# A change to a kernel

A Trainium2 kernel in raw Bass. Each change is traced through the code before it is run; then its result is given, and at the end why.

## The inputs

From the reference program:

~~~python
D_MODEL = 1024
BATCH = 1
SEQ = 512
DEPTH = 1
CHUNK = 64
Q_BLOCK = 128
EPS = 1e-6
POOL_WIDTH = D_MODEL // 4
POOL_WINDOWS = (2, 4, 8, 16)
POOL_GROUPS = len(POOL_WINDOWS)
POOL_GROUP = POOL_WIDTH // POOL_GROUPS
GLA_WIDTH = D_MODEL // 4
GLA_HEADS = 4
GLA_HEAD_DIM = GLA_WIDTH // GLA_HEADS
GLA_GATE_RANK = 16
GLA_TAU = 16.0
FOX_WIDTH = D_MODEL - POOL_WIDTH - GLA_WIDTH
FOX_HEAD_DIM = 64
FOX_HEADS = FOX_WIDTH // FOX_HEAD_DIM
D_FF = ((-(-8 * D_MODEL // 3)) + 255) // 256 * 256
IN_SIZES = (POOL_WIDTH,
            GLA_WIDTH, GLA_WIDTH, GLA_WIDTH, GLA_WIDTH,
            GLA_GATE_RANK,
            FOX_WIDTH, FOX_WIDTH, FOX_WIDTH,
            FOX_HEADS)
IN_WIDTH = sum(IN_SIZES)
MLA_HEADS = 8
MLA_NOPE = 64
MLA_ROPE = 32
MLA_V = 64
MLA_Q_RANK = 384
MLA_KV_RANK = 256
ROPE_BASE = 10000.0
MLA_WIDTH = MLA_HEADS * MLA_V
DSA_HEADS = 8
DSA_HEAD_DIM = 64
DSA_WIDTH = DSA_HEADS * DSA_HEAD_DIM
IDX_HEADS = 8
IDX_DIM = 32
TOPK_MAX = 256
REL_BUCKETS = 32
def setup_inputs(seed=0):
    out = dict(first_inputs(seed))
    for name, value in second_inputs(seed + 1).items():
        if name != "x":
            out[name + "_2"] = value
    return out
def setup_inputs(seed=0):
    import zlib
    import numpy as np
    out = dict(_drawn_inputs(seed))
    spreads = {}
    factors = {'ln1': 3.177,
     'b_a': 3.667,
     'gla_gn': 7.651,
     'ln2': 3.874,
     'norm_g_2': 4.293,
     'g_q_lat_2': 8.0,
     'g_kv_lat_2': 8.0}
    for name, (base, spread) in spreads.items():
        noise = np.random.default_rng([zlib.crc32(name.encode()), seed]).standard_normal(out[name].shape)
        drawn = base * np.exp(spread * noise) if base else spread * noise
        out[name] = __import__('jax').numpy.asarray(drawn.astype(out[name].dtype))
    for name, factor in factors.items():
        out[name] = (out[name] * factor).astype(out[name].dtype)
    return out
~~~

## The kernel

This version passes the check below. Parts that the changes do not touch are left out, as marked.

~~~python
from contextlib import ExitStack
import numpy as np
import concourse.bass as bass
from concourse import mybir
from concourse.alu_op_type import AluOpType as ALU
F32 = mybir.dt.float32
F32R = mybir.dt.float32r
BF16 = mybir.dt.bfloat16
ACT = mybir.ActivationFunctionType
AX = mybir.AxisListType.X
D = 1024
T = 512
# ... lines 13 to 21 stand in the diff
BIG = 1.0e30
GONE = -3.0e38
REL = 640
NST, NW = 3, 4
RANKS = 3
LN_EXP = "natural_log_exp_and_others"
OFF = {1: 0, 2: 256, 3: 640}
O_POOL, O_GQ, O_GK, O_GV, O_GG, O_GA = 0, 256, 512, 768, 1024, 1280
O_FQ, O_FK, O_FV, O_FF = 1296, 1808, 2320, 2832
P_QL, P_CKV, P_KR, P_ZA = 0, 384, 640, 672
P_QB, P_KB, P_VB, P_ZB = 1184, 1696, 2208, 2720
P_QI, P_KI, P_WI, P_GA, P_GB = 3232, 3488, 3520, 3528, 4552
VEC = {}
_at = 0
for _name, _n in (("ln1", 8), ("ln2", 8), ("ln_f", 8), ("norm_g_2", 8), ("final_g_2", 8),
                  ("pool_scale", 2), ("b_a", 2), ("gla_gn", 2), ("g_q_lat_2", 3),
                  ("g_kv_lat_2", 2), ("b_f", 1)):
    VEC[_name] = (_at, _n)
    _at += _n
NVEC = _at
class Signal:
    def __init__(self, sem, by=1):
        self.sem, self.by, self.n, self.total, self.value = sem, by, 0, 0, {}
    def tick(self, *names):
        self.n += self.by
        for name in names:
            self.value[name] = self.n
        return self.sem, self.by
    def __call__(self, name=None):
        return self, name
    def start_over(self):
        self.total, self.n = self.n, 0
class Queue:
    def __init__(self, e, counting=False):
        self.e, self.counting, self.passed = e, counting, {}
    def wait_ge(self, *points):
        if self.counting:
            return
        need = {}
        for point in points:
            if point is None:
                continue
            signal, name = point
            value = signal.total if name is None else signal.value[name]
            if value > max(self.passed.get(id(signal), 0), need.get(id(signal), (0, 0))[1]):
                need[id(signal)] = signal, value
        for key, (signal, value) in need.items():
            self.passed[key] = value
            self.e.wait_ge(signal.sem, value)
# ... lines 71 to 90 left out
def weave(main, side, per):
# ... lines 92 to 94 left out
    for n, _ in enumerate(main):
        due += rates[min(n, len(rates) - 1)]
        while live and due >= 1:
            due -= 1
            got = next(side, "end")
# ... lines 100 to 110 left out
def cols(c0, n=128):
    return tuple(range(c0, c0 + n))
# ... lines 113 to 119 left out
def build(nc, wall, xT, vecs, wa, wp, relb, cf, cph, coh, cb, scratch, outT):
    plan = []
    ctx = ExitStack()
    with ctx:
        KB = 1024
        place = {"at": 16896}
        def at(name, shape, dt, off):
            return nc.alloc_sbuf_tensor_at(name, shape, dt, offset=off)
        def fixed(name, shape, dt=F32):
            size = int(np.prod(shape[1:])) * (2 if dt == BF16 else 4)
            t = at(name, shape, dt, place["at"])
            place["at"] += (size + 31) // 32 * 32
            return t
        X = fixed("X", [128, NK, T])
        HH = fixed("HH", [128, NK, T], F32R)
        HL = fixed("HL", [128, NK, T], F32R)
# ... lines 136 to 139 left out
        RT_at = place["at"]
        RT = fixed("RT", [128, T])
        bias_2 = at("bias_2", [128, 384], F32, RT_at)
        f_rows = at("f_rows", [24, T], F32, RT_at)
# ... lines 144 to 149 left out
        Rf_at = place["at"]
        Rf = fixed("Rf", [128, T])
        rtok = fixed("rtok", [128, 24])
        SS = at("SS", [128, 6, 512], F32, place["at"])
        acc0 = fixed("acc0", [128, T])
        acc1_at = place["at"]
        acc = [acc0, fixed("acc1", [128, T])]
        sq_at = [place["at"], place["at"] + 4 * T]
        sqb = [fixed("sq0", [128, T]), fixed("sq1", [128, T])]
        tmp_at = place["at"]
        tmpb = [fixed("tmp0", [128, T]), fixed("tmp1", [128, T])]
        tmp_r = [at(f"tmp{i}_r", [128, T], F32R, tmp_at + 4 * T * i) for i in range(2)]
# ... lines 162 to 165 left out
        w_sm = at("w_sm", [128, NK, 32], F32, acc1_at + KB)
        rbs = fixed("rbs", [32, 8])
        wa_sb = at("wa_sb", [128, 256], F32, Rf_at)
        wp_sb = at("wp_sb", [128, 2, 128], F32, Rf_at + KB)
        gmask = at("gmask", [128, 128], F32, acc1_at)
        gones = at("gones", [128, 128], F32, acc1_at + 512)
        R = (place["at"] + 511) // 512 * 512
        assert R + 94 * KB <= 229368, R + 94 * KB - 229368
        def sub(name, shape, dt, off):
            return at(name, shape, dt, R + int(off * KB))
# ... lines 176 to 213 left out
        NB = ("A11", "A12", "A22", "s1", "s2", "s3", "s4")
# ... lines 215 to 217 left out
        GA = sub("GA", [128, 6, 2, T], F32R, 70)
# ... lines 219 to 221 left out
        c_p, c_u2 = at("c_p", [128, 256], F32, Rf_at), at("c_u2", [128, 256], F32, Rf_at + KB)
        c_u3 = at("c_u3", [128, 256], F32, RT_at)
# ... lines 224 to 237 left out
        sq0, sq1 = (at(f"sq{i}_late", [128, T], F32R, o) for i, o in enumerate(sq_at))
# ... lines 239 to 279 left out
        w_hi, w_low_v, w_low_g = signal("w_hi"), signal("w_low_v"), signal("w_low_g")
        fill = signal("fill")
        hi, low = signal("hi"), signal("low")
        square, square_v, total_v, total_g = signal("square"), signal("square_v"), signal("total_v"), signal("total_g")
        dense, sums = signal("dense"), signal("sums")
# ... lines 285 to 297 left out
        gate_up, gate_up_g, merge = signal("gate_up"), signal("gate_up_g"), signal("merge")
        norm2_v, norm2_g, norm2_a = signal("norm2_v"), signal("norm2_g"), signal("norm2_a")
# ... lines 300 to 315 left out
        slots = {"next": 0, "user": [None] * (2 * NW)}
        NUP = NU - 2 * (NPAIR - OLD_PAIRS)
        block_at, managed, line_up = {}, set(), []
        count = {"tile": 0, "split": 0, "unit": 0}
        now = {"low": w_low_v, "due": 0.0, "per": 0.0, "product": None, "ahead": NST}
# ... lines 321 to 325 left out
        def slot(n, user):
            if slots["next"] % (2 * NW) + n > 2 * NW:
                slots["next"] += 1
            at_s = slots["next"] % (2 * NW)
            slots["next"] += n
# ... lines 331 to 333 left out
        def split():
            u = count["split"]
            if u < NUP:
                count["split"] += 1
                unit_low[u] = now["low"] if now["low"] != "dma" else w_low_d[u % NW]
                line_until(("unit", u))
                do("split", u=u, ahead=now["ahead"], before=before_of[u])
# ... lines 341 to 344 left out
                return
            while item not in block_at and (item[0] != "unit" or item[1] not in unit_at):
                got = line_up.pop(0)
                if got[0] == "unit":
                    unit_at[got[1]], before_of[got[1]] = slot(2, got)
                else:
                    block_at[got] = slot(1, ("block", got))
        def tile(what):
            t = count["tile"]
            count["tile"] += 1
            plan.append(what)
            while count["split"] <= min(t // UT + 2, NUP - 1) and count["split"] not in managed:
                split()
            return t
        def step_behind():
            for work in (first, behind):
                while work:
                    got = next(work[0], "end")
                    if got == "end":
                        work.pop(0)
                    elif got == "not yet":
                        break
                    else:
                        return
        def go_behind():
            now["due"] = now["due"] + now["per"] if first or behind else 0.0
            while now["due"] >= 1 and (first or behind):
                now["due"] -= 1
                step_behind()
        HALVES = {"h1": (HH, HL), "h2": (HH, HL), "h3": (HH, HL), "mix": (MH, ML), "lk": (LKH, LKL), "lq": (LQH, LQL),
# ... lines 375 to 383 stand in the diff
            c = max(c for c in range(5) if CHUNKS[c] <= j)
            return f"gu{c}", j - CHUNKS[c]
        def product(name, mat, k0, column, x, n, out, x0=0, ring=None):
            ring = ring or d_ring
            i, b, free = ring.take()
            part = []
            for k in range(n):
                while (x, x0 + k) not in known:
                    yield "not yet"
                part.append((tile((mat, k0 + k, column)), k))
                if k % 2 == 1 or k == n - 1:
                    do("mm", name=name, tiles=part, n=n, x=x, x0=x0, b=b, free=free)
                    part = []
                    if k < n - 1:
                        go_behind()
                        yield
            now["product"] = name
            ring.give(i, out(b))
            yield
        def even():
            if count["tile"] % 2:
                t = tile((None, 0, ()))
                if t % UT == UT - 1:
                    unit_end[t // UT] = now["product"]
        def product_tok(name, mat, column, x, out):
            even()
            tiles = []
            for k in range(NK):
                tiles.append((tile((mat, k, column[:128])), k))
                tile((mat, k, column[128:]))
            for tb in range(4):
# ... lines 415 to 421 left out
                now["product"] = (name, tb)
# ... lines 423 to 451 left out
        for c in range(NK):
            do("halve_x", c=c)
            known.add(("h1", c))
            if c < 2:
                do("split_first", half=c)
                if c == 0:
                    unit_low[0], count["split"] = w_low_v, 1
                    unit_at[0], _ = slot(2, ("unit", 0))
            elif c in (2, 4):
                split()
# ... lines 462 to 542 left out
        def gla_pairs():
            first, second = gla_pair(0), gla_pair(1)
            for step in range(4):
                next(first)
# ... lines 547 to 550 left out
            for _ in range(3):
                next(first)
                yield
            for _ in first:
                next(second)
# ... lines 556 to 576 left out
        def pool_out():
            for j in range(2):
# ... lines 579 to 582 left out
                tmp_ring.give(m, low(("mix", j)))
# ... lines 584 to 588 left out
        def attention(pairs, p_ring, pt_ring):
# ... lines 590 to 613 left out
            def step_d():
                s = to_d.pop(0)
                if s["a"] == "fox":
                    do("take_y", t1=None, free1=None, **{n: s[n] for n in ("u", "a", "p_no", "y", "z")})
                    y_ring.give(s["y_i"], low((s["to"], s["to_n"])))
                else:
# ... lines 620 to 622 left out
                    tmp_ring.give(j, low((s["to"], s["to_n"])))
# ... lines 624 to 709 left out
        next(gen)
# ... lines 711 to 720 left out
        def beside_gla():
            yield from product("gk1", "w_in", 0, cols(O_GK + 128), "h1", NK, scaled("gk1", g_k[:, 1, :], 1.0, norm=n1))
            yield from gla_query(1)
            now["low"] = w_low_g
# ... lines 725 to 729 left out
        now["per"] = 1.0
# ... lines 731 to 747 left out
        def wo_rest(m):
            def out(b):
                do("add_x", name=("wo", m, 1), m=m, b=b)
                add_square(("n2", m), total_v, X[:, m, :], None, out_v(("wo", m, 1)))
                halve_next("h2", m, dense(hold_h1))
# ... lines 753 to 757 left out
        def fox_side():
# ... lines 759 to 769 left out
            now["low"] = w_low_v
        now["per"] = 2.0
# ... lines 772 to 776 left out
        now["per"] = 0.0
# ... lines 778 to 787 left out
        def gate_out(j):
            def out(b):
                do("ffn_gate", jj=j, b=b)
                return out_v(("gate", j))
            return out
        def up_out(j):
            def out(b):
                do("ffn_up", jj=j, b=b)
                known.add(chunk_of(j))
                return out_v(("up", j))
            return out
        def halves_normed():
# ... lines 800 to 802 left out
            for what in ("s1", "s3", "s2", "s4"):
                do("norm2", what=what)
                yield
            for name in ("A11", "s1", "A22", "s2", "s4", "A12", "s3"):
                do("norm2", what="halves", name=name)
                yield
        def make(g, name):
            line_until((g, name))
            do("w_block", g=g, name=name, before=block_at[g, name][1])
            follower = {"B22": "T1", "T2": "T3"}.get(name)
            if follower:
                do("b_add", g=g, name=follower, after=name)
        def seven(g, name, x, b, start, *waits):
            do("mm_seven", g=g, name=name, x=x, b=b, start=start, waits=waits)
        def corner_of(g, name, b, p):
            do("corner", g=g, name=name, b=b, p=p)
        open_of = {}
        def group_at(g, period, at):
            if not OLD_PAIRS <= g < NPAIR:
                return
            o = open_of.setdefault(g, {})
            x = (period, at)
            if x == (-2, 6):
                do("b_load", g=g, name="B22")
            elif x == (-1, 0):
                do("b_load", g=g, name="B11")
            elif x == (-1, 2):
                make(g, "B22")
            elif x == (-1, 3):
                do("b_load", g=g, name="B21")
            elif x == (-1, 4):
                make(g, "B11")
# ... lines 835 to 845 stand in the diff
                make(g, "B21")
                seven(g, "T1", "s1", o["z"][:, 256:512], True)
            elif x == (0, 4):
                seven(g, "T2", "s2", o["y"][:, 0:256], False, partial((g, "p")))
            elif x == (0, 5):
                do("partial", g=g, name="u2", b=o["y"], dst=c_u2)
                make(g, "T4")
                o["wi"], o["w"], free = t_ring.take()
                seven(g, "B21", "A12", o["w"][:, 0:256], True, free)
            elif x == (0, 6):
                make(g, "T3")
                corner_of(g, "C11", o["w"], c_p)
                t_ring.give(o["wi"], corner((g, "C11")))
            elif x == (1, 0):
                seven(g, "T3", "s3", o["y"][:, 0:256], False, partial((g, "u2")))
            elif x == (1, 1):
                do("partial", g=g, name="u3", b=o["y"], dst=c_u3)
                y_ring.give(o["yi"], partial((g, "u3")))
                corner_of(g, "C22", o["z"], c_u3)
            elif x == (1, 2):
                seven(g, "T4", "A22", o["z"][:, 256:512], False, corner((g, "C22")))
            elif x == (1, 3):
                corner_of(g, "C21", o["z"], c_u2)
                s_ring.give(o["zi"], corner((g, "C21")))
# ... lines 870 to 884 stand in the diff
                do("add_x", name=("down", m, 4), m=m, b=b)
                i, sq, free = sq_ring.take()
                do("square_wide", m=m, s=sq, free=free)
                sq_ring.give(i, total_g(("n3", m)))
                add_square(("n3f", m), total_g, X[:, m, :], None, out_v(("down", m, 4)))
                halve_next("h3", m, dense(("down", 7, 3)))
                return out_v(("down", m, 4))
            return out
        nh = halves_normed()
        def down(c):
            n = CHUNKS[c + 1] - CHUNKS[c]
            for m in range(8):
                yield from product(("down", m, c), "w_down", CHUNKS[c], cols(128 * m), f"gu{c}", n,
                                   down_rest(m) if c == 4 else add_x(("down", m, c), m))
        assert count["tile"] % UT == 0
        at_unit = count["tile"] // UT + 2 * OLD_PAIRS
        unit_of = {OLD_PAIRS + n: at_unit + i for i, n in enumerate(WITH_UNIT)}
        managed.update(at_unit + i for i in range(len(WITH_UNIT) + 1))
        line_up.append((OLD_PAIRS, "B11"))
        for g in range(OLD_PAIRS, NPAIR + 1):
            for of, name in ((g - 1, "T3"), (g, "B22"), (g - 1, "T4"), (g, "T1"), (g, "T2"), (g, "B21"), (g + 1, "B11")):
                if OLD_PAIRS <= of < NPAIR:
                    line_up.append((of, name))
                if g == NPAIR and name == "T3":
# ... lines 909 to 915 stand in the diff
            up_gen = product(("up", j), "w_gu", 0, cols(DFF + j * 128), "h2", NK, up_out(j))
            if j == 0:
                for _ in range(3):
                    next(gate_gen)
                ffn_norm(lambda: (next(up_gen), next(up_gen)))
                next(up_gen)
                left -= 6
                nh = halves_normed()
            for gen in (gate_gen, up_gen):
                for _ in gen:
                    left -= 1
                    if left == 7:
# ... lines 928 to 943 stand in the diff
                step(g, 8)
                next(downs)
                next(downs)
                next(downs)
            else:
                step(g, 7)
                step(g, 8)
        last = NPAIR - 1
        assert not line_up, line_up
        group_at(last, 1, 0)
        next(downs)
        group_at(last, 1, 1)
        group_at(last, 1, 2)
        next(downs)
# ... lines 958 to 973 stand in the diff
            norm("n3f", acc[0], total_g(("n3f", 7)), Rf, D)
            token_norm("n3t", "n3", Rb, 0)
        n3 = norm_a("n3")
        do("rel_in")
        e_ring = Ring([bank[6], bank[7], bank[0], bank[1]])
        e_ring.free = y_ring.free + d_ring.free
        later = []
        def put_off(name, out):
            def late(b):
                later.append(lambda: out(b))
                return out_v(name)
            return late
        run(product("is", "w_in_2", 0, cols(P_KI, 32) + cols(P_WI, 8) + (-1,) * 24 + cols(P_KR, 32)
                    + cols(P_KR + 16, 16) + cols(P_KR, 16), "h3", NK,
                    put_off("is", scaled("is", i_s[:, :], 1.0, norm=n3)), ring=e_ring))
        gen = product("qi0", "w_in_2", 0, cols(P_QI), "h3", NK,
                      put_off("qi0", scaled("qi0", i_q[:, 0, :], 32.0 ** -0.5, norm=n3)), ring=e_ring)
        next(gen)
        norm3()
        run(gen)
        run(product("qi1", "w_in_2", 0, cols(P_QI + 128), "h3", NK,
                    put_off("qi1", scaled("qi1", i_q[:, 1, :], 32.0 ** -0.5, norm=n3)), ring=e_ring))
        for out in later:
            out()
        y_ring.free, d_ring.free = e_ring.free[0:2], e_ring.free[2:4]
        d_ring.n = y_ring.n = 0
        def bias_rows():
            for c in range(2):
                i, b, free = t_ring.take()
                do("bias_row", c=c, b=b, free=free)
# ... lines 1004 to 1013 left out
        now["per"] = 0.0
# ... lines 1015 to 1032 left out
        def lat_out(c, x, name, line):
            def out(b):
# ... lines 1035 to 1039 left out
                def low_part():
                    do("latent_low", c=c, x=x, t=t)
                    tmp_ring.give(m, low((x, c)))
# ... lines 1043 to 1131 left out
        now["low"] = w_low_g
        side = chain(latents(), mla_v(), mla_products(0))
        for _ in range(9):
            next(side)
# ... lines 1136 to 1150 left out
        def dsa_v():
            for c2 in range(2):
                def out(b, tb, c2=c2):
                    do("out_tok", name=f"bv{c2}", tb=tb, dst=b_v[:, tb, c2 * 256:c2 * 256 + 256], b=b,
                       scale=rtok[:, tb:tb + 1], norm=norm_v("n3t"), free=[dense("uq7")])
# ... lines 1156 to 1268 left out
        now["per"] = 0.0
        now["ahead"] = NST - 1
        side = mla_side()
        for _ in range(3):
            next(side)
# ... lines 1274 to 1278 left out
        now["low"] = w_low_v
        gt_ring, mt_ring = Ring(g_late), Ring(zb)
        for m in range(8):
# ... lines 1282 to 1286 left out
            mt_ring.give(q[0], low(("mg", m)))
# ... lines 1288 to 1301 left out
        last = [d_ring.take() for _ in range(2)]
        norms = [t_ring.take() for _ in range(2)]
        squares = [sq_ring.take() for _ in range(2)]
        do("last_mm", h=0, tiles=tiles, b=last[0][1], free=last[0][2])
        do("last_sums", b=[n[1] for n in norms], free=[n[2] for n in norms])
        do("last_add", h=0, b=last[0][1], sq=squares[0][1], free=squares[0][2])
        do("weigh", m=6)
        do("last_mm", h=1, tiles=tiles[:4], b=last[1][1], free=last[1][2])
        do("last_sum", h=0, b=norms[0][1], sq=squares[0][1])
        do("last_mm", h=1, tiles=tiles[4:], b=last[1][1], free=None)
        do("last_scale", h=0, ms=[0], b=norms[0][1])
        do("last_scale_g", h=0, ms=[4, 5, 6])
        do("last_add", h=1, b=last[1][1], sq=squares[1][1], free=squares[1][2])
# ... lines 1315 to 1328 left out
        for g in range(OLD_PAIRS, NPAIR):
# ... lines 1330 to 1332 left out
        def used(user):
# ... lines 1334 to 1336 left out
            return product_end(u) if kind == "block" else dense(unit_end.get(u, ("unit", u)))
        def partial_free(g, name):
            if g == OLD_PAIRS:
                return []
            return [corner((g - 1, {"p": "C11", "u2": "C21", "u3": "C22"}[name]))]
        def wall_block(g, name):
            u, c = {"B11": (0, 0), "B22": (0, 512), "B12": (1, 0), "B21": (1, 512)}[name]
            return wall[NUP + 2 * (g - OLD_PAIRS) + u, :, c:c + 512]
        def place_of(g, name):
            return {"B11": 2, "T3": 2, "B21": 4}.get(name, 0) + g % 2
# ... lines 1347 to 1354 left out
        def sync_program(q):
            e = q.e
            loads = [1]
            def load(u):
                while loads[0] <= min(u, NUP - 1):
                    n = loads[0]
                    loads[0] += 1
                    if n >= NST:
                        back = n - NST
                        q.wait_ge(w_hi(back) if unit_low[back] is w_low_d[back % NW] else split_low(back))
                    e.dma_start(WS[:, n % NST, :], wall[n]).then_inc(*w_in[n % NST].tick(n))
            for kind, s in steps:
# ... lines 1367 to 1386 left out
                elif kind == "b_load":
                    g, name = s["g"], s["name"]
                    i = place_of(g, name)
                    if g - 2 < OLD_PAIRS:
# ... lines 1391 to 1396 left out
                elif kind == "split" or kind == "split_first" and s["half"]:
                    load(s.get("u", 0) + s.get("ahead", NST))
# ... lines 1399 to 1432 left out
                elif kind == "rel_in":
                    q.wait_ge(dense(("down", 7, 4)))
# ... lines 1435 to 1463 left out
                elif kind == "bias_in":
# ... lines 1465 to 1467 left out
                    q.wait_ge(s["free"], copies_out[hd](), dense("uq7"))
# ... lines 1469 to 1474 left out
        def tensor_program(q):
# ... lines 1476 to 1481 left out
            for kind, s in steps:
# ... lines 1483 to 1486 left out
                elif kind == "mm":
                    b, n = s["b"], s["n"]
                    for t, k in s["tiles"]:
# ... lines 1490 to 1492 left out
                        q.wait_ge(s["free"] if k == 0 else None, split_low(t // UT), low((s["x"], at_k)))
# ... lines 1494 to 1497 left out
                        if ends:
                            m.then_inc(*dense.tick(*ends))
                elif kind == "mm_seven":
# ... lines 1501 to 1503 left out
                    q.wait_ge(*s["waits"], block_low((g, name)), low(("n2", s["x"])))
# ... lines 1505 to 1511 left out
                elif kind == "mm_firsts":
                    k = s["k"]
                    for t, b in zip(s["tiles"], s["b"]):
                        q.wait_ge(hi(("h1", k)), w_hi("first" if t < 4 else t // UT))
                        e.matmul(b[:, :], weights(t)[0], HH[:, k, :], start=k == 0, stop=False)
                    for t, b in zip(s["tiles"], s["b"]):
                        q.wait_ge(low(("h1", k)))
                        e.matmul(b[:, :], weights(t)[0], HL[:, k, :], start=False, stop=False)
                    for name, t, b in zip(s["names"], s["tiles"], s["b"]):
                        q.wait_ge(w_low_v("first") if t < 4 else split_low(t // UT))
                        m = e.matmul(b[:, :], weights(t)[1], HH[:, k, :], start=False, stop=k == NK - 1)
                        ends = unit_ends([t], 1) + ([name] if k == NK - 1 else [])
                        if ends:
                            m.then_inc(*dense.tick(*ends))
                elif kind == "mm_ranks":
# ... lines 1527 to 1530 left out
                    m.then_inc(*dense.tick("sm", ("unit", RANKS)))
# ... lines 1532 to 1534 left out
                elif kind == "mm_tok":
                    xh, xl = HALVES[s["x"]]
                    b, cs = s["b"], slice(s["tb"] * 128, s["tb"] * 128 + 128)
                    for t, k in s["tiles"]:
                        wh, wl = weights(t, 256)
                        q.wait_ge(s["free"] if k == 0 else None, split_low(t // UT), low((s["x"], k)))
# ... lines 1541 to 1543 left out
                        if k == NK - 1:
                            ends = unit_ends([t0 for t0, _ in s["every"]], 2) if s["tb"] == 3 else []
                            m.then_inc(*dense.tick((s["name"], s["tb"]), *ends))
                elif kind == "mm_av":
                    cs = slice(s["tb"] * 128, s["tb"] * 128 + 128)
                    for t, c2, k in s["tiles"]:
                        wh, wl = weights(t, 256)
                        b = s["b"][:, 256 * c2:256 * c2 + 256]
                        q.wait_ge(s["free"], split_low(t // UT), low(("lk", k)))
# ... lines 1553 to 1556 left out
                    m.then_inc(*dense.tick(("av", s["tb"]), *ends))
# ... lines 1558 to 1676 left out
                elif kind == "last_mm":
                    cs, b = halves[s["h"]], s["b"][:, 0:256]
                    for t, k in s["tiles"]:
                        wh, wl = weights(t)
                        q.wait_ge(s["free"] if k == 0 else None, split_low(t // UT), low(("mg", k)))
# ... lines 1682 to 1687 left out
                        if ends:
                            m.then_inc(*dense.tick(*ends))
# ... lines 1690 to 1697 left out
        def scalar_program(q):
            e = q.e
            for kind, s in steps:
# ... lines 1701 to 1703 left out
                elif kind == "split" and s["u"] != RANKS:
# ... lines 1705 to 1715 left out
                elif kind == "halve_x":
                    c = s["c"]
                    q.wait_ge(x_in[c](), vecs_in())
                    e.activation(HH[:, c, :], X[:, c, :], ACT.Copy, scale=vec("ln1", c)).then_inc(*hi.tick(("h1", c)))
# ... lines 1720 to 1726 left out
                elif kind == "norm":
                    name, r = s["name"], s["r"]
                    q.wait_ge(sums(name), fill("eps"), corner((NPAIR - 1, "C21")) if name == "n3" else None)
# ... lines 1730 to 1736 left out
                elif kind == "out_tok":
                    q.wait_ge(dense((s["name"], s["tb"])), s["norm"], *(s["free"] or []))
# ... lines 1739 to 1777 left out
                elif kind == "gla_qe":
                    q.wait_ge(gla_v(("last", s["hp"])))
# ... lines 1780 to 1837 left out
                elif kind == "halve_next":
                    m = s["m"]
                    scale = vec("ln2", m) if s["what"] == "h2" else rtok[:, 8 + m:9 + m]
                    x_name = ("wo", m, 1) if s["what"] == "h2" else ("down", m, 4)
                    q.wait_ge(out_v(x_name), s["free"], None if s["what"] == "h2" else norm_v("gain"))
                    e.activation(HH[:, m, :], X[:, m, :], ACT.Copy, scale=scale).then_inc(*hi.tick((s["what"], m)))
                elif kind == "w_block":
                    g, name = s["g"], s["name"]
                    at_s, i = block_at[g, name][0], place_of(g, name)
                    ready = block_in[i] if name[0] == "B" else block_sum[i] if name in ("T1", "T3") else block_add
                    q.wait_ge(ready((g, name)), *(used(x) for x in s["before"]))
                    e.activation(block_of(WH, at_s), SS[:, i, :], ACT.Copy).then_inc(*block_hi.tick((g, name)))
                elif kind == "partial":
                    g, name = s["g"], s["name"]
                    q.wait_ge(product_end((g, {"p": "B11", "u2": "T2", "u3": "T3"}[name])),
                              *partial_free(g, name))
                    e.activation(s["dst"][:, :], s["b"][:, 0:256], ACT.Copy, scale=-1.0 if name == "u3" else 1.0).then_inc(
                        *partial.tick((g, name)))
                elif kind == "norm2" and s["what"] == "halves":
                    name = s["name"]
                    if name[0] == "A":
                        q.wait_ge(norm2_v(("n", 3 if name == "A11" else 7)))
                    else:
                        q.wait_ge(norm2_v(name) if name in ("s1", "s2") else norm2_g(name))
                    e.activation(NH[name][0][:, :, :].rearrange("p a n -> p (a n)"),
                                 NF[:, NF_at[name]:NF_at[name] + 1024], ACT.Copy,
                                 scale=-1.0 if name == "A22" else 1.0).then_inc(*norm2_a.tick(name))
                elif kind == "ffn_gate":
                    jj = s["jj"]
                    q.wait_ge(out_v(("gate", jj)), silu(("ffn", jj - 2)) if jj >= 2 else None)
                    e.activation(fs[jj % 2][:, :], fg[jj % 2][:, :], ACT.Tanh).then_inc(*tanh.tick(("ffn", jj)))
                elif kind == "seven_tanh":
                    g = s["g"]
                    q.wait_ge(corner((g, "C21")), silu(("ffn", g - 2)))
                    e.activation(fs[g % 2][:, :], fg[g % 2][:, :], ACT.Tanh, scale=0.5).then_inc(*tanh.tick(("ffn", g)))
# ... lines 1873 to 1883 stand in the diff
                    q.wait_ge(row_p(c))
                    e.activation(brow[:, 320 * c:320 * c + 320], s["b"][0:8, 0:320], ACT.Copy).then_inc(*row_a.tick(c))
                elif kind == "bstack_high":
                    i, hl, what, st = s["i"], s["hl"], s["what"], b_st[min(s["p"], 2)]
                    hd, r = 2 * s["p"] + hl, slice(64 * hl, 64 * hl + 64)
                    q.wait_ge(out_v(f"{what}b{s['p']}"), s["free"], dense("uq7"))
                    if what == "q":
                        e.activation(b_s1[i][r, :], st[0][r, :], ACT.Copy).then_inc(*bstack_a.tick((what, hd)))
                    else:
                        e.activation(b_m1[i][r, :], st[1][r, :], ACT.Copy).then_inc(*bstack_a.tick((what, hd)))
                elif kind == "index_keys":
                    q.wait_ge(out_v("is"))
                    e.activation(i_kk[0:32, :], i_s[0:32, :], ACT.Copy).then_inc(*istack_a.tick("k"))
                    e.activation(i_kk[32:64, :], i_s[0:32, :], ACT.Copy).then_inc(*istack_a.tick("k2"))
                elif kind == "index_stack":
                    j = s["j"]
                    q.wait_ge(out_v(f"qi{j}"))
                    e.activation(i_qh[:, j, :], i_q[:, j, :], ACT.Copy).then_inc(*istack_a.tick(("q", j)))
                elif kind == "index_weights":
                    q.wait_ge(idx_p("w"))
                    e.activation(wi[:, :, :].rearrange("p a b -> p (a b)"), s["b"][:, 0:32], ACT.Copy,
                                 scale=8.0 ** -0.5).then_inc(*idx_a.tick("w"))
                elif kind == "index":
                    n, key = 128 * (s["i"] + 1), (s["i"], s["hd"])
                    q.wait_ge(idx_p(key), s["free_t"])
                    e.activation(s["t"][:, 0:n], s["b"][:, 0:n], ACT.Relu).then_inc(*idx_a.tick(key))
                elif kind == "latent_high":
                    c, x = s["c"], s["x"]
                    q.wait_ge(out_v(s["name"]))
                    e.activation(HALVES[x][0][:, c, :], s["t"][:, :], ACT.Copy,
# ... lines 1914 to 1946 left out
        def vector_program(q):
            e = q.e
            for kind, s in steps:
                if kind == "split":
                    u = s["u"]
                    if u == RANKS:
# ... lines 1953 to 1955 left out
                        e.tensor_tensor(w_sm[:, :, :], staged, ln1, ALU.mult).then_inc(*w_low_v.tick(u))
                    elif unit_low[u] is w_low_v:
                        q.wait_ge(w_hi(u))
                        e.tensor_tensor(unit_span(WL, u), WS[:, u % NST, :], f32(unit_span(WH, u)),
                                        ALU.subtract).then_inc(*w_low_v.tick(u))
                elif kind == "split_first":
                    cs = slice(512 * s["half"], 512 * s["half"] + 512)
                    q.wait_ge(w_hi(0 if s["half"] else "first"))
                    e.tensor_tensor(WL[:, 0, cs], WS[:, 0, cs], f32(WH[:, 0, cs]), ALU.subtract).then_inc(
                        *w_low_v.tick(0 if s["half"] else "first"))
                elif kind == "halve_x":
                    c = s["c"]
                    q.wait_ge(hi(("h1", c)))
                    e.scalar_tensor_tensor(HL[:, c, :], X[:, c, :], vec("ln1", c), f32(HH[:, c, :]), ALU.mult,
                                           ALU.subtract).then_inc(*low.tick(("h1", c)))
# ... lines 1971 to 1990 left out
                elif kind == "square_wide":
                    m = s["m"]
                    q.wait_ge(out_v(("down", m, 4)), norm_v("wide"), s["free"])
                    e.scalar_tensor_tensor(s["s"][:, :], X[:, m, :], rtok[:, 16 + m:17 + m], X[:, m, :], ALU.mult,
                                           ALU.mult).then_inc(*square_v.tick(m))
                elif kind == "scaled":
                    q.wait_ge(dense(s["name"]), s["norm"], *(s["free"] or []))
# ... lines 1998 to 2062 left out
                elif kind == "gla_qe":
# ... lines 2064 to 2068 left out
                    e.tensor_tensor(s["t4"][:, :].rearrange("p (n c) -> p n c", c=64),
                                    bc[:, :, 63:64].broadcast_to([128, 8, 64]), bc, ALU.subtract).then_inc(
                        *gla_v.tick(("last", hp)))
# ... lines 2072 to 2110 left out
                elif kind == "gla_out":
# ... lines 2112 to 2116 left out
                    e.tensor_tensor(ML[:, 2 + hp, :], o, f32(MH[:, 2 + hp, :]), ALU.subtract).then_inc(
                        *low.tick(("mix", 2 + hp)))
# ... lines 2119 to 2129 left out
                elif kind == "pool_out":
                    j = s["j"]
                    q.wait_ge(hi(("mix", j)), rows_in())
                    e.tensor_tensor(ML[:, j, :], s["t1"][:, :], f32(MH[:, j, :]), ALU.subtract).then_inc(
                        *low.tick(("mix", j)))
# ... lines 2135 to 2157 left out
                elif kind == "take_y":
                    p, t1 = s["p_no"], s["t1"]
                    if s["a"] == "fox":
                        q.wait_ge(hi(("mix", 4 + p)))
                        e.tensor_tensor(ML[:, 4 + p, :], s["y"][:, :], f32(MH[:, 4 + p, :]), ALU.subtract).then_inc(
                            *low.tick(("mix", 4 + p)))
                    else:
# ... lines 2165 to 2168 left out
                        e.tensor_tensor(to_l[:, p, :], t1[:, :], f32(to_h[:, p, :]), ALU.subtract).then_inc(
                            *low.tick(key))
                elif kind == "add_x":
                    m = s["m"]
                    q.wait_ge(dense(s["name"]), last_v(("x", m)) if s["name"][0] == "out" else None)
                    e.tensor_tensor(X[:, m, :], X[:, m, :], s["b"][:, :], ALU.add).then_inc(*out_v.tick(s["name"]))
                elif kind == "halve_next":
# ... lines 2176 to 2178 left out
                    e.scalar_tensor_tensor(HL[:, m, :], X[:, m, :], scale, f32(HH[:, m, :]), ALU.mult,
                                           ALU.subtract).then_inc(*low.tick((s["what"], m)))
                elif kind == "w_block":
                    g, name = s["g"], s["name"]
                    at_s, i = block_at[g, name][0], place_of(g, name)
                    if name in ("T2", "T4"):
                        term, prior = {"T2": ("B11", "T1"), "T4": ("B21", "T2")}[name]
# ... lines 2186 to 2191 left out
                elif kind == "corner":
                    g, name, b = s["g"], s["name"], s["b"]
                    if name == "C11":
                        q.wait_ge(product_end((g, "B21")), partial((g, "p")),
                                  gate_up(g - 2) if g - 2 >= OLD_PAIRS else gate_up_g(g - 2))
# ... lines 2197 to 2201 left out
                    else:
                        q.wait_ge(product_end((g, "T3")), partial((g, "u3")),
                                  hi(chunk_of(g - 2)), low(chunk_of(g - 2)))
# ... lines 2205 to 2214 left out
                elif kind == "seven_mult":
                    g = s["g"]
                    q.wait_ge(silu(("ffn", g)), corner((g, "C22")))
                    e.tensor_tensor(fa[g % 2][:, :], fa[g % 2][:, :], fg[g % 2][:, :], ALU.mult).then_inc(*gate_up.tick(g))
                elif kind == "seven_low":
# ... lines 2220 to 2222 left out
                    e.scalar_tensor_tensor(gl, fa[g % 2][:, :], 0.5, f32(gh), ALU.mult, ALU.subtract).then_inc(
                        *low.tick(chunk_of(g)))
                elif kind == "norm2" and s["what"] == "n":
# ... lines 2226 to 2230 left out
                    e.scalar_tensor_tensor(dst, X[:, k, :].rearrange("p (h n) -> p h n", h=2), vec("ln2", k),
                                           Rb[:, :].rearrange("p (h n) -> p h n", h=2), ALU.mult, ALU.mult).then_inc(
                        *norm2_v.tick(("n", k)))
                elif kind == "norm2" and s["what"] in ("s1", "s2"):
                    what = s["what"]
                    o, p, r = (NF[:, NF_at[n]:NF_at[n] + 1024] for n in (what, *{"s1": ("A21", "A11"), "s2": ("s1", "A22")}[what]))
                    q.wait_ge(norm2_v(("n", 7)) if what == "s1" else norm2_v("s1"))
                    e.tensor_tensor(o, p, r, ALU.subtract).then_inc(*norm2_v.tick(what))
                elif kind == "norm2" and s["what"] == "halves":
                    name = s["name"]
                    q.wait_ge(norm2_a(name), {"A11": norm2_v("s1"), "A12": norm2_g("s4"), "s2": norm2_g("s4"),
                                              "s1": norm2_v("s2"), "A22": norm2_g("s3")}.get(name),
                              norm2_v("s2") if name == "A22" else None)
                    e.scalar_tensor_tensor(NH[name][1][:, :, :].rearrange("p a n -> p (a n)"),
                                           NF[:, NF_at[name]:NF_at[name] + 1024], -1.0 if name == "A22" else 1.0,
                                           f32(NH[name][0][:, :, :].rearrange("p a n -> p (a n)")),
                                           ALU.mult, ALU.subtract).then_inc(*low.tick(("n2", name)))
                elif kind == "ffn_gate":
                    jj = s["jj"]
                    g = fg[jj % 2]
                    q.wait_ge(dense(("gate", jj)), norm_a("n2"), gate_up_g(jj - 2) if jj >= 2 else None)
                    e.scalar_tensor_tensor(g[:, :], s["b"][:, :], 0.5, Rb[:, :], ALU.mult, ALU.mult).then_inc(
                        *out_v.tick(("gate", jj)))
                    q.wait_ge(tanh(("ffn", jj)))
                    e.scalar_tensor_tensor(g[:, :], fs[jj % 2][:, :], 1.0, g[:, :], ALU.add, ALU.mult).then_inc(
                        *silu.tick(("ffn", jj)))
                elif kind == "ffn_up":
                    jj = s["jj"]
                    a = fa[jj % 2]
                    gh, gl = half_of(*chunk_of(jj))
                    q.wait_ge(dense(("up", jj)), low(chunk_of(jj - 2)) if jj >= 2 else None)
                    e.tensor_tensor(a[:, :], s["b"][:, :], Rb[:, :], ALU.mult).then_inc(*out_v.tick(("up", jj)))
                    q.wait_ge(hi(chunk_of(jj)))
                    e.tensor_tensor(gl, a[:, :], f32(gh), ALU.subtract).then_inc(*low.tick(chunk_of(jj)))
# ... lines 2265 to 2273 left out
                elif kind == "bstack_low":
                    i, hl, what, st = s["i"], s["hl"], s["what"], b_st[min(s["p"], 2)]
                    hd, r, o = 2 * s["p"] + hl, slice(64 * hl, 64 * hl + 64), slice(64 - 64 * hl, 128 - 64 * hl)
                    q.wait_ge(bstack_a((what, hd)), s["free"], dense("uq7"))
# ... lines 2278 to 2327 left out
                elif kind == "latent":
                    q.wait_ge(dense(s["name"]), n3, s["free"])
                    e.tensor_tensor(s["t"][:, :], s["b"][:, :], Rb[:, :], ALU.mult).then_inc(*out_v.tick(s["name"]))
                elif kind == "latent_low":
# ... lines 2332 to 2334 left out
                    e.scalar_tensor_tensor(xl[:, c, :], s["t"][:, :], vec("g_kv_lat_2" if x == "lk" else "g_q_lat_2", c),
                                           f32(xh[:, c, :]), ALU.mult, ALU.subtract).then_inc(*low.tick((x, c)))
# ... lines 2337 to 2339 left out
                elif kind == "mla_k":
                    r = slice(64 * s["hl"], 64 * s["hl"] + 64)
                    q.wait_ge(dense(f"uk{s['p']}"), norm_a("lk"), s["free"])
                    e.tensor_tensor(s["dst"][0:64, :], s["b"][r, :], RK[r, :], ALU.mult).then_inc(*out_v.tick(s["name"]))
                elif kind == "mla_q":
                    q.wait_ge(dense(s["name"]), norm_v("lq"), s["free"])
                    e.scalar_tensor_tensor(s["dst"][:, :], s["b"][:, :], 96.0 ** -0.5, RQ[:, :], ALU.mult,
                                           ALU.mult).then_inc(*out_v.tick(s["name"]))
                elif kind == "merge_gate":
                    q.wait_ge(dense(s["name"]), s["free"])
                    e.scalar_tensor_tensor(s["g"][:, :], s["b"][:, :], 0.5, Rb[:, :], ALU.mult, ALU.mult).then_inc(
                        *out_v.tick(s["name"]))
                elif kind == "merge_y":
                    q.wait_ge(dense(s["name"]), tanh(s["gate"]), s["free"])
                    e.scalar_tensor_tensor(s["q"][:, :], s["g"][:, :], 1.0, s["b"][:, :], ALU.add, ALU.mult).then_inc(
                        *out_v.tick(s["name"]))
                elif kind == "merge":
                    m = s["m"]
                    q.wait_ge(hi(("mg", m)))
                    e.scalar_tensor_tensor(MGL[:, m, :], s["q"][:, :], 0.5, f32(MGH[:, m, :]), ALU.mult,
                                           ALU.subtract).then_inc(*low.tick(("mg", m)))
# ... lines 2361 to 2363 left out
                elif kind == "last_add":
                    h = s["h"]
                    q.wait_ge(dense(("out", 7, h)), last_v(("x", 7)))
# ... lines 2367 to 2374 left out
        def gpsimd_program(q):
# ... lines 2376 to 2380 left out
            for kind, s in steps:
# ... lines 2382 to 2398 left out
                elif kind == "split":
# ... lines 2400 to 2420 left out
                elif kind == "pool_sums":
# ... lines 2422 to 2425 left out
                    for step in range(4):
                        dst = p_a[step % 2]
                        own = slice(step // 2, 2)
                        for c in range(2):
                            cs, back = slice(16 + 256 * c, 272 + 256 * c), slice(16 + 256 * c - w, 272 + 256 * c - w)
                            q.wait_ge(before[0], out_v("pu1"), pool_g(("sum", step - 1)) if step else pool_g(("zero", 2)))
                            e.tensor_tensor(dst[:, own, cs], src[:, own, cs], src[:, own, back], ALU.add).then_inc(
# ... lines 2433 to 2444 left out
                elif kind == "b_add":
                    g, name = s["g"], s["name"]
                    i = place_of(g, name)
                    q.wait_ge(block_low((g, "B22")) if name == "T1" else block_low((g, "B11")),
                              block_add((g, "T2")) if name == "T3" else None)
                    e.dma_start(SS[:, i, :], wall_block(g, "B12"), accum_op=ALU.add).then_inc(*block_sum[i].tick((g, name)))
                elif kind == "norm2" and s["what"] in ("s3", "s4"):
                    what = s["what"]
                    for c in range(4):
                        o, p, r = (NF[:, NF_at[n] + 256 * c:NF_at[n] + 256 * c + 256]
                                   for n in (what, *{"s3": ("A22", "A21"), "s4": ("A12", "s2")}[what]))
                        q.wait_ge(before[0], norm2_v(("n", 7)) if what == "s3" else norm2_v("s2"))
                        e.tensor_tensor(o, p, r, ALU.subtract if what == "s3" else ALU.add).then_inc(
                            *tick(norm2_g, what if c == 3 else (what, c)))
                elif kind == "ffn_up":
                    jj = s["jj"]
                    a = fa[jj % 2]
                    q.wait_ge(before[0], out_v(("up", jj)), silu(("ffn", jj)))
                    e.tensor_tensor(a[:, :], a[:, :], fg[jj % 2][:, :], ALU.mult).then_inc(*tick(gate_up_g, jj))
# ... lines 2464 to 2541 left out
def kernel(**inputs):
# ... lines 2543 to 2577 left out
    for name, (at, n) in VEC.items():
        g = a[name].reshape(-1)
        if name == "b_f":
            v[32:40, at] = g
        else:
            v[:, at:at + n] = g.reshape(n, 128).T
# ... lines 2584 to 2595 left out
~~~

## The check

Each version is built for the chip and then run in the instruction-level simulator with its race detector on. The run must end, and the outputs must be finite and agree with the reference within bounds. A version can fail by a data race, a semaphore race, a deadlock, NaN or inf, wrong values, a read of memory that it has not written, or a refusal by the build. The simulator fills memory that was never written with NaN and refuses most reads of bytes that still belong to an earlier tile.

## Change 1, to the kernel above

~~~diff
--- before.py
+++ after.py
@@ -13,9 +13,9 @@
 NK = D // 128
 DFF = 2816
 NPAIR = DFF // 128
-OLD_PAIRS = 4
-CHUNKS = (0, 4, 8, 12, 16, 22)
-WITH_UNIT = (0, 1, 2, 3, 4, 5, 6, 7, 8, 9, 10, 11, 12, 14, 16)
+OLD_PAIRS = 6
+CHUNKS = (0, 6, 10, 14, 16, 22)
+WITH_UNIT = tuple(range(15))
 EPS = 1e-6
 UT = 8
 NTILES = 1296
@@ -375,9 +375,10 @@
                   "ya": (YAH, YAL), "yb": (YBH, YBL), "mg": (MGH, MGL)}
         def half_of(x, k):
             if x[:2] == "gu":
-                if int(x[2:]) % 2:
-                    return HH[:, k, :], HL[:, k, :]
-                return GA[:, k, 0, :], GA[:, k, 1, :]
+                if x in ("gu0", "gu4"):
+                    return GA[:, k, 0, :], GA[:, k, 1, :]
+                k = k + 4 if x == "gu2" else k
+                return HH[:, k, :], HL[:, k, :]
             xh, xl = HALVES[x]
             return xh[:, k, :], xl[:, k, :]
         def chunk_of(j):
@@ -835,11 +836,12 @@
             elif x == (-1, 6):
                 o["yi"], o["y"], free = y_ring.take()
                 seven(g, "B11", "A11", o["y"][:, 0:256], True, free)
+            elif x == (-1, 8):
+                make(g, "T1")
             elif x == (0, 0):
                 do("partial", g=g, name="p", b=o["y"], dst=c_p)
-                make(g, "T1")
+                make(g, "T2")
             elif x == (0, 1):
-                make(g, "T2")
                 o["zi"], o["z"], free = s_ring.take()
                 seven(g, "B22", "s4", o["z"][:, 0:256], True, free)
             elif x == (0, 3):
@@ -870,15 +872,15 @@
                 do("seven_tanh", g=g)
             elif x == (1, 4):
                 do("seven_silu", g=g)
-            elif x == (1, 6):
+            elif x == (1, 5):
                 do("seven_mult", g=g)
-            elif x == (1, 7):
+            elif x == ((2, 0) if g == CHUNKS[3] else (1, 6)):
                 do("seven_hi", g=g)
-            elif x == (1, 8):
+            elif x == ((2, 1) if g == CHUNKS[3] else (1, 7)):
                 do("seven_low", g=g)
                 known.add(chunk_of(g))
         def step(g, at):
-            for back in (2, 1, 0, -1) if at in (0, 1, 2, 4) else (2, 0, 1, -1):
+            for back in (-1, 0, 1, -2) if at == 1 else (2, 1, 0, -1, -2):
                 group_at(g + back, -back, at)
         def down_rest(m):
             def out(b):
@@ -909,7 +911,6 @@
                     line_up.append(("unit", at_unit + len(WITH_UNIT)))
             if g in unit_of:
                 line_up.append(("unit", unit_of[g]))
-        now["low"] = "dma"
         left = 8 * OLD_PAIRS
         for j in range(OLD_PAIRS):
             gate_gen = product(("gate", j), "w_gu", 0, cols(j * 128), "h2", NK, gate_out(j))
@@ -928,16 +929,18 @@
                         group_at(OLD_PAIRS, -2, 6)
                     if left < 7:
                         step(OLD_PAIRS - 1, 6 - left)
-                    next(nh, None)
+                    if j:
+                        next(nh, None)
         assert left == 0, left
         run(nh)
         now["low"] = w_low_v
+        group_at(OLD_PAIRS, -1, 8)
         downs = chain(*(down(c) for c in range(5)))
         for g in range(OLD_PAIRS, NPAIR):
             for at in range(7):
+                if at == 2 and (g in unit_of or g == NPAIR - 1):
+                    split()
                 step(g, at)
-                if at == 4 and (g in unit_of or g == NPAIR - 1):
-                    split()
             if g in unit_of:
                 step(g, 7)
                 next(downs)
@@ -958,16 +961,18 @@
         group_at(last, 1, 3)
         group_at(last, 1, 4)
         next(downs)
+        group_at(last, 1, 5)
         group_at(last, 1, 6)
+        next(downs)
         group_at(last, 1, 7)
-        next(downs)
-        group_at(last, 1, 8)
         assert count["tile"] == UT * (at_unit + len(WITH_UNIT) + 1)
         do("gain_product")
         do("load_ln")
         sq_ring.free = [block_low((last, "T4"))] * 2
         tmp_ring.free = [block_low((last, "T4"))] * 2
+        now["low"] = "dma"
         run(downs)
+        now["low"] = w_low_v
         def norm3():
             norm("n3", acc[1], total_g(("n3", 7)), Rb, D, 1)
         def norm_first():
@@ -1873,11 +1878,11 @@
                 elif kind == "seven_hi":
                     g = s["g"]
                     c = int(chunk_of(g)[0][2:])
-                    q.wait_ge(gate_up(g), dense(("down", 7, c - 2) if c > 1 else ("up", OLD_PAIRS - 1)))
+                    q.wait_ge(gate_up(g), dense({3: ("down", 7, 4), 4: ("down", 7, 0)}.get(c, ("up", OLD_PAIRS - 1))))
                     e.activation(half_of(*chunk_of(g))[0], fa[g % 2][:, :], ACT.Copy, scale=0.5).then_inc(*hi.tick(chunk_of(g)))
                 elif kind == "ffn_up":
                     jj = s["jj"]
-                    q.wait_ge(gate_up_g(jj))
+                    q.wait_ge(gate_up_g(jj), norm2_v("s1") if jj > 3 else None, norm2_g("s3") if jj > 3 else None)
                     e.activation(half_of(*chunk_of(jj))[0], fa[jj % 2][:, :], ACT.Copy).then_inc(*hi.tick(chunk_of(jj)))
                 elif kind == "bias_row":
                     c = s["c"]
~~~

### Trace

1. The hunks in order.
- Constants: `OLD_PAIRS` 4→6, `CHUNKS` to `(0, 6, 10, 14, 16, 22)`, `WITH_UNIT` to 0..14.
- `half_of`: gu0 and gu4 live in GA; gu1, gu2 and gu3 live in HH/HL, with gu2 shifted by 4.
- `group_at`: T1 is made at (-1, 8) and T2 at (0, 0).
- `group_at` tail: `seven_mult`, `seven_hi` and `seven_low` come one step earlier, except that pair 14 has hi/low at (2, 0)/(2, 1).
- `step`: a new order of periods, with -2 added.
- `now["low"] = "dma"` leaves the gate/up phase and wraps `run(downs)`.
- `next(nh)` runs only if `j`; `group_at(OLD_PAIRS, -1, 8)` is added; `split()` moves to at 2.
- The end of the last pair is re-timed.
- Scalar program: `seven_hi` has a new table of dense waits; `ffn_up` gets two norm2 waits for jj > 3.

2. Chunk map. `chunk_of(j)` takes the largest c in 0..4 with `CHUNKS[c] <= j`. Pairs 0..5 give gu0 k 0..5; 6..9 give gu1 k 0..3; 10..13 give gu2 k 0..3; 14..15 give gu3 k 0..1; 16..21 give gu4 k 0..5. GA has shape `[128, 6, 2, T]`, so k 5 fits. HH has NK = 8 slots: gu1 uses 0..3, gu2 uses 4..7, gu3 uses 0..1. All indices are inside their tensors. Reuse: gu3 overwrites gu1's slots 0 and 1, and gu4 overwrites gu0's GA slots.

3. Does the count of tiles still meet its assert? `at_unit` adds 2*6 = 12 units, which are the 96 gate/up tiles. Then 16 units = 128 tiles are required by `count["tile"] == UT * (at_unit + len(WITH_UNIT) + 1)`. Each `next(downs)` makes two tiles. A pair in `unit_of` has one after `step(g, 7)` and three after `step(g, 8)`, so 4 × 15 = 60. The tail has 4. The sum is 64 nexts, 128 tiles. It agrees.

4. Is each chunk known when the down products reach it? Chunk 0 takes 3 nexts for each of 8 m, 24 in all, and is done after pair 11. Chunk 1 takes 16 (total 40), pairs 12..15. Chunk 2 takes 16 (total 56), pairs 16..19. Chunk 3 takes 8 (total 64), pair 20 and the tail. gu1's last pair is 9, known at (1, 7) in period 10, before 12. gu2's last is 13, known in period 14. gu3's pair 15 is known in period 16. The generator does not stall on "not yet".

5. What does the reuse of HH slots by gu3 need? The reads of gu1 end with product `("down", 7, 1)`, which is traced at next 40, the end of pair 15. Pair 14's `seven_hi` was moved to (2, 0), that is g = 16 at step 0, just after it. `step` at 0 visits back = -2, but also back = 2, where `group_at(14, ...)` for g = 16 is `group_at(g - 2, 2, 0)` only under the sign convention. The call is `group_at(g + back, -back, at)`, so back = -2 gives pair 14 with period 2. The call is therefore made, in the tuple `(2, 1, 0, -1, -2)`. For at 1 the tuple `(-1, 0, 1, -2)` also has -2, so `seven_low` is emitted.

6. What does the emitted instruction wait for? The scalar line is `q.wait_ge(gate_up(g), dense({3: ("down", 7, 4), 4: ("down", 7, 0)}.get(c, ("up", OLD_PAIRS - 1))))`. For g = 14, c = 3, so the wait is `dense(("down", 7, 4))`. Names are `("down", m, c)` in `down(c)`, so this is the last m of the last chunk, the same point that `rel_in` waits on. The old rule `c - 2` gave `("down", 7, 1)` for c = 3. Is this merely a stricter wait that can still be met?

7. The dense value comes from the tensor queue. `Signal.start_over` keeps names across a counting pass and `wait_ge` takes `signal.value[name]`, so a name of a later tick resolves to that later count rather than to an error. Before the tensor queue increments dense for `("down", 7, 4)`, it must run, in program order, the chunk 3 products. Their `mm` waits `low((s["x"], at_k))` with x = "gu3" and at_k 0. That low tick is `low.tick(chunk_of(14))`, made by the vector's `seven_low`. It reads `f32(gh)`, the half that `seven_hi` writes; its wait line is left out, but the tick is in any case not the only link.

8. A second link uses printed lines alone. Scalar is a strict FIFO, so after pair 14's `seven_hi` it cannot issue later work: `w_block` for the high halves of later pairs (`block_hi`), `seven_tanh` for later pairs, or `("n3")` work. Tensor cannot finish pairs 17..21 without these: `partial((g, "p"))`, which `seven(g, "T2", ...)` waits on, is a scalar tick. So tensor halts in about pair 16 or 17, long before `("down", 7, 4)`. Scalar waits for tensor and tensor waits for scalar. The cycle does not depend on timing.

9. Could an earlier pass of the dense counter satisfy it? `("down", 7, 4)` is traced after next 64, inside `run(downs)`, while pair 14's wait is issued at period 16. Dense only rises by tensor increments in order, so the count cannot be reached early.

10. The other entries. c = 4 waits `("down", 7, 0)`, done at next 24, before pair 16: sound for the GA slots. c = 1 and 2 wait `("up", 5)`, the last reader of h2 in HH: sound, because `product(("up", j), ...)` reads "h2" and comes after the gate product on the same queue.

11. `ffn_up` for jj 4 and 5 now writes GA slots 4 and 5 and waits on `norm2_v("s1")` and `norm2_g("s3")`. Where NF lies is left out. `nh` yields s1 and s3 first and starts after j = 0, so these steps precede jj = 4 in program order and cannot form a cycle.

12. T2 at (0, 0) and T1 at (-1, 8) keep T1 before T2. For pair 6, `group_at(OLD_PAIRS, -1, 8)` supplies T1, since no main-loop step does. The slot order of blocks rests partly on left-out lines, and nothing printed contradicts it.

13. Weighing. Layout, tile counts and readiness of chunks agree. The certain fault is pair 14's wait on `("down", 7, 4)`, a product downstream of that very write, so a hang is forecast on every schedule. A build assertion in unseen slot code is the only competitor, and no printed line supports it.

Verdict before the run: it deadlocks (chance of passing: 3 in 100).

### Result

The version deadlocked.

~~~text
DeadlockException: Deadlock detected!
simulate(): machine quiescent with 42 timeline(s) still parked — deadlock:
  core 0 I-1604: parked on SemWait { wait: SyncWait { sync_type: semaphore, id: 147, ant_name: Some("dense"), wait_mode: sem_ge_imm, wait_value: Some(108), wait_reg: None }, receive_overhead_ns: 8 }
  core 0 I-3782: parked on SemWait { wait: SyncWait { sync_type: semaphore, id: 208, ant_name: Some("partial"), wait_mode: sem_ge_imm, wait_value: Some(31), wait_reg: None }, receive_overhead_ns: 11 }
  core 0 I-504: parked on SemWait { wait: SyncWait { sync_type: semaphore, id: 138, ant_name: Some("w_low_v"), wait_mode: sem_ge_imm, wait_value: Some(33), wait_reg: None }, receive_overhead_ns: 0 }
  core 0 I-5707: parked on SemWait { wait: SyncWait { sync_type: semaphore, id: 196, ant_name: Some("block_low"), wait_mode: sem_ge_imm, wait_value: Some(75), wait_reg: None }, receive_overhead_ns: 8 }
  core 0 I-9285: parked on SemWait { wait: SyncWait { sync_type: semaphore, id: 209, ant_name: Some("corner"), wait_mode: sem_ge_imm, wait_value: Some(29), wait_reg: None }, receive_overhead_ns: 29 }
[cut]
~~~

## Trying a fix

Step 6 found it: pair 14's `seven_hi` waits for `("down", 7, 4)`, likely `dense` 108. Scalar stops before `partial((15, "u3"))`, the 31st; vector needs that for `C22`, `corner` 29, on which tensor's `T4` waits. The printed message is cut.

~~~diff
--- before.py
+++ after.py
@@ -1879,5 +1879,5 @@
                     g = s["g"]
                     c = int(chunk_of(g)[0][2:])
-                    q.wait_ge(gate_up(g), dense({3: ("down", 7, 4), 4: ("down", 7, 0)}.get(c, ("up", OLD_PAIRS - 1))))
+                    q.wait_ge(gate_up(g), dense({3: ("down", 7, 1), 4: ("down", 7, 0)}.get(c, ("up", OLD_PAIRS - 1))))
                     e.activation(half_of(*chunk_of(g))[0], fa[g % 2][:, :], ACT.Copy, scale=0.5).then_inc(*hi.tick(chunk_of(g)))
                 elif kind == "ffn_up":
~~~

`("down", 7, 1)` is the last reader of gu1, whose slots 0 and 1 gu3 takes over. It is the 40th `next(downs)`, at the end of pair 15's period, just ahead of pair 14's `seven_hi`, so the wait can be met and still guards the slots. No count or space changes. The hang may have hidden a fault in the moved `now["low"] = "dma"` stretch or in the block slots, whose lines are partly left out; passing is still more likely. Chance of passing: 77 in 100.

The patched version passed the check.

The run confirms that with `("down", 7, 1)` the cycle is gone, in the simulator only; the patched version was not run on a chip. The patch cures the fault, gives up no part of the change and leaves gu1's slots guarded. That `dense` 108 is the scalar wait stays likely, not shown. The moved `now["low"] = "dma"` and the block slots, feared over left-out lines, passed with the whole; no run tested either alone.

## Why change 1 failed

The deciding rule comes from the code: a queue must not wait for an increment that needs that queue's own later work. Before the change, `c - 2` named `("down", 7, 1)` for chunk 3, the last read of the slots that it overwrites and a product that needs nothing of chunk 3. The Trainium skill's ScalarE FIFO and its account of unsatisfiable semaphore waits say that a chip would hang too; not run.

The trace in hindsight. The forecast was right, and step 6 decided it, with step 7 closing a cycle through gu3's low half. Step 8's link is true for pairs 17..21, whose `partial((g, "p"))` ticks lie behind the stuck wait, but it is not the first to bind, and "tensor halts in about pair 16 or 17" is loose. `step` at 0 visits back 0 before back -2, so pair 16's p is issued before pair 14's `seven_hi`. By the counts in the try, the halt is at pair 15's T4, in period 16. Recounted and sound: 24, 40, 56 and 64 nexts, 128 tiles, and the chunk map. Steps 11 and 12 rested partly on left-out lines (NF's place, the block slots); the patched version keeps both arrangements and passes, which settles them for this check. Step 11's "`nh` yields s1 and s3 first" is loose: s1 and s3 wait for `norm2_v(("n", 7))`, so the `n` steps must come before them; its conclusion, no cycle, stands. The trace named no second fault.

To carry over. When a buffer reuse map changes, check that each wait before an overwrite names the last reader of the old contents or a point ordered after it, and that this point can be reached without the new contents and without any work behind the wait on its own queue.
